# Rolled, software-pipelined attention loop: ordering of the value matmuls on TensorE against the evacuation of their PSUM bank

A Trainium2 kernel in raw Bass, reviewed for correctness before it was run.

## The reference

~~~python
import jax, jax.numpy as jnp
from jax import lax
import numpy as np
D_MODEL = 2048
BATCH = 1
SEQ = 256
DEPTH = 2
GRID_W = 64
Q_BLOCK = 128
NORM_EPS = 1e-6
ROPE_THETA = 10000.0
HEAD_DIM = 128
ATTN_HEADS = D_MODEL // (2 * HEAD_DIM)
ATTN_KV_HEADS = ATTN_HEADS // 4
ATTN_WIDTH = ATTN_HEADS * HEAD_DIM
KV_WIDTH = ATTN_KV_HEADS * HEAD_DIM
CONV_GROUPS = 8
CONV_WIDTH = D_MODEL // 2
CONV_K = 3
IN0_WIDTH = ATTN_WIDTH + 2 * KV_WIDTH + 3 * CONV_WIDTH
MIX0_WIDTH = ATTN_WIDTH + CONV_WIDTH
MLA_HEADS = D_MODEL // 128
MLA_NOPE = 128
MLA_ROPE = 64
MLA_V = 128
Q_LORA = 512
KV_LORA = 512
MLA_DOWN_WIDTH = Q_LORA + KV_LORA + MLA_ROPE
D_FF = 4 * D_MODEL
N_EVEN = (DEPTH + 1) // 2
N_ODD = DEPTH // 2
kernel_name = 'hybrid_gqa_shortconv_mla_encoder'
def rms_norm(x, g):
    xf = x.astype(jnp.float32)
    y = xf * lax.rsqrt(jnp.mean(xf * xf, axis=-1, keepdims=True) + NORM_EPS)
    return (y * g.astype(jnp.float32)).astype(x.dtype)
def axial_rope_angles(seq, rot_dim):
    rows = seq // GRID_W
    row = jnp.repeat(jnp.arange(rows, dtype=jnp.float32), GRID_W)
    col = jnp.tile(jnp.arange(GRID_W, dtype=jnp.float32), rows)
    axis_dim = rot_dim // 2
    inv_freq = ROPE_THETA ** (-jnp.arange(0, axis_dim, 2, dtype=jnp.float32) / axis_dim)
    ang = jnp.concatenate([row[:, None] * inv_freq, col[:, None] * inv_freq], axis=-1)
    return jnp.cos(ang), jnp.sin(ang)
def apply_rope(x, cos, sin):
    xf = x.astype(jnp.float32).reshape(x.shape[:-1] + (-1, 2))
    x1, x2 = xf[..., 0], xf[..., 1]
    out = jnp.stack([x1 * cos - x2 * sin, x1 * sin + x2 * cos], axis=-1)
    return out.reshape(x.shape).astype(x.dtype)
def gqa_attention(q, k, v):
    b, s, h, dh = q.shape
    kvh = k.shape[2]
    g = h // kvh
    nblk = s // Q_BLOCK
    qb = q.reshape(b, nblk, Q_BLOCK, kvh, g, dh).transpose(1, 0, 2, 3, 4, 5)
    scale = dh ** -0.5
    def block(q_blk):
        sc = jnp.einsum('bqkgd,bskd->bkgqs', q_blk, k).astype(jnp.float32) * scale
        p = jax.nn.softmax(sc, axis=-1).astype(v.dtype)
        return jnp.einsum('bkgqs,bskd->bqkgd', p, v)
    out = lax.map(block, qb)
    return out.transpose(1, 0, 2, 3, 4, 5).reshape(b, s, h * dh)
def mla_attention(q_nope, q_rope, k_nope, k_rope, v):
    b, s, h, dn = q_nope.shape
    dr = q_rope.shape[-1]
    nblk = s // Q_BLOCK
    qn = q_nope.reshape(b, nblk, Q_BLOCK, h, dn).transpose(1, 0, 2, 3, 4)
    qr = q_rope.reshape(b, nblk, Q_BLOCK, h, dr).transpose(1, 0, 2, 3, 4)
    scale = (dn + dr) ** -0.5
    def block(args):
        qn_blk, qr_blk = args
        sc = (jnp.einsum('bqhd,bshd->bhqs', qn_blk, k_nope)
              + jnp.einsum('bqhr,bsr->bhqs', qr_blk, k_rope)).astype(jnp.float32) * scale
        p = jax.nn.softmax(sc, axis=-1).astype(v.dtype)
        return jnp.einsum('bhqs,bshd->bqhd', p, v)
    out = lax.map(block, (qn, qr))
    return out.transpose(1, 0, 2, 3, 4).reshape(b, s, h * v.shape[-1])
def even_mixer(h, w_in, q_norm_g, k_norm_g, conv_w, w_out, cos, sin):
    b, s, _ = h.shape
    proj = h @ w_in
    o1 = ATTN_WIDTH
    o2 = o1 + KV_WIDTH
    o3 = o2 + KV_WIDTH
    o4 = o3 + CONV_WIDTH
    o5 = o4 + CONV_WIDTH
    q, k, v, gate_b, gate_c, u = jnp.split(proj, [o1, o2, o3, o4, o5], axis=-1)
    cos_h, sin_h = cos[:, None, :], sin[:, None, :]
    q = apply_rope(rms_norm(q.reshape(b, s, ATTN_HEADS, HEAD_DIM), q_norm_g), cos_h, sin_h)
    k = apply_rope(rms_norm(k.reshape(b, s, ATTN_KV_HEADS, HEAD_DIM), k_norm_g), cos_h, sin_h)
    v = v.reshape(b, s, ATTN_KV_HEADS, HEAD_DIM)
    attn = gqa_attention(q, k, v)
    conv_in = gate_c * u
    conv = lax.conv_general_dilated(
        conv_in, conv_w[:, None, :].astype(conv_in.dtype), window_strides=(1,), padding='SAME',
        dimension_numbers=('NWC', 'WIO', 'NWC'), feature_group_count=CONV_WIDTH)
    sconv = gate_b * conv
    return jnp.concatenate([attn, sconv], axis=-1) @ w_out
def odd_mixer(h, w_down, q_lat_g, kv_lat_g, w_uq, w_ukv, w_o, cos, sin):
    b, s, _ = h.shape
    lat = h @ w_down
    c_q, c_kv, k_rope = jnp.split(lat, [Q_LORA, Q_LORA + KV_LORA], axis=-1)
    q = (rms_norm(c_q, q_lat_g) @ w_uq).reshape(b, s, MLA_HEADS, MLA_NOPE + MLA_ROPE)
    q_nope, q_rope = q[..., :MLA_NOPE], q[..., MLA_NOPE:]
    q_rope = apply_rope(q_rope, cos[:, None, :], sin[:, None, :])
    k_rope = apply_rope(k_rope, cos, sin)
    kv = (rms_norm(c_kv, kv_lat_g) @ w_ukv).reshape(b, s, MLA_HEADS, MLA_NOPE + MLA_V)
    k_nope, v = kv[..., :MLA_NOPE], kv[..., MLA_NOPE:]
    attn = mla_attention(q_nope, q_rope, k_nope, k_rope, v)
    return attn @ w_o
def squared_relu_mlp(h, w_up, w_dn):
    return jnp.square(jax.nn.relu(h @ w_up)) @ w_dn
def setup_inputs(seed: int = 0) -> dict:
    key = jax.random.key(seed)
    ks = jax.random.split(key, 20)
    def w(k, shape, fan_in):
        return jax.random.normal(k, shape, jnp.float32) * (fan_in ** -0.5)
    def gain(k, shape):
        return 1.0 + 0.02 * jax.random.normal(k, shape, jnp.float32)
    return {
        'x': jax.random.normal(ks[0], (BATCH, SEQ, D_MODEL), jnp.float32),
        'even_norm_g': gain(ks[1], (N_EVEN, D_MODEL)),
        'even_w_in': w(ks[2], (N_EVEN, D_MODEL, IN0_WIDTH), D_MODEL),
        'even_q_norm_g': gain(ks[3], (N_EVEN, HEAD_DIM)),
        'even_k_norm_g': gain(ks[4], (N_EVEN, HEAD_DIM)),
        'even_conv_w': w(ks[5], (N_EVEN, CONV_K, CONV_WIDTH), CONV_K),
        'even_w_out': w(ks[6], (N_EVEN, MIX0_WIDTH, D_MODEL), MIX0_WIDTH),
        'odd_norm_g': gain(ks[7], (N_ODD, D_MODEL)),
        'odd_w_down': w(ks[8], (N_ODD, D_MODEL, MLA_DOWN_WIDTH), D_MODEL),
        'odd_q_lat_g': gain(ks[9], (N_ODD, Q_LORA)),
        'odd_kv_lat_g': gain(ks[10], (N_ODD, KV_LORA)),
        'odd_w_uq': w(ks[11], (N_ODD, Q_LORA, MLA_HEADS * (MLA_NOPE + MLA_ROPE)), Q_LORA),
        'odd_w_ukv': w(ks[12], (N_ODD, KV_LORA, MLA_HEADS * (MLA_NOPE + MLA_V)), KV_LORA),
        'odd_w_o': w(ks[13], (N_ODD, MLA_HEADS * MLA_V, D_MODEL), MLA_HEADS * MLA_V),
        'mlp_norm_g': gain(ks[14], (DEPTH, D_MODEL)),
        'mlp_w_up': w(ks[15], (DEPTH, D_MODEL, D_FF), D_MODEL),
        'mlp_w_down': w(ks[16], (DEPTH, D_FF, D_MODEL), D_FF),
        'final_norm_g': gain(ks[17], (D_MODEL,)),
    }
def reference(x, even_norm_g, even_w_in, even_q_norm_g, even_k_norm_g, even_conv_w, even_w_out,
              odd_norm_g, odd_w_down, odd_q_lat_g, odd_kv_lat_g, odd_w_uq, odd_w_ukv, odd_w_o,
              mlp_norm_g, mlp_w_up, mlp_w_down, final_norm_g):
    s = x.shape[1]
    cos_a, sin_a = axial_rope_angles(s, HEAD_DIM)
    cos_c, sin_c = axial_rope_angles(s, MLA_ROPE)
    h = x
    for layer in range(DEPTH):
        i = layer // 2
        if layer % 2 == 0:
            h = h + even_mixer(rms_norm(h, even_norm_g[i]), even_w_in[i], even_q_norm_g[i],
                               even_k_norm_g[i], even_conv_w[i], even_w_out[i], cos_a, sin_a)
        else:
            h = h + odd_mixer(rms_norm(h, odd_norm_g[i]), odd_w_down[i], odd_q_lat_g[i],
                              odd_kv_lat_g[i], odd_w_uq[i], odd_w_ukv[i], odd_w_o[i], cos_c, sin_c)
        h = h + squared_relu_mlp(rms_norm(h, mlp_norm_g[layer]), mlp_w_up[layer], mlp_w_down[layer])
    return rms_norm(h, final_norm_g)
_drawn_inputs = setup_inputs
def setup_inputs(seed=0):
    import zlib
    import numpy as np
    out = dict(_drawn_inputs(seed))
    spreads = {}
    factors = {'even_q_norm_g': 8.0,
     'even_k_norm_g': 8.0,
     'odd_norm_g': 8.0,
     'odd_q_lat_g': 8.0,
     'odd_kv_lat_g': 8.0,
     'final_norm_g': 2.831}
    for name, (base, spread) in spreads.items():
        noise = np.random.default_rng([zlib.crc32(name.encode()), seed]).standard_normal(out[name].shape)
        drawn = base * np.exp(spread * noise) if base else spread * noise
        out[name] = __import__('jax').numpy.asarray(drawn.astype(out[name].dtype))
    for name, factor in factors.items():
        out[name] = (out[name] * factor).astype(out[name].dtype)
    return out
~~~

## The kernel before

This version failed with a data race:

~~~text
PsumBankConflict: PSUM bank conflict (core 0): DVE READ(ps) and the earlier PE WRITE(ps) both use PSUM bank 6, partitions 0-31, and nothing orders them: the earlier instruction is PE instruction #965 and engine DVE is only synchronized with PE instructions through #951. Two engines may not access one 2048-byte PSUM bank within the same 32-partition quadrant at the same time, reads included and whether or not their bytes overlap (here partitions 0-127 on PE and 0-127 on DVE): the bank is one single-ported RAM per partition and the hardware does not arbitrate. On trn2 the NEFF runs to completion and NRT reports TRAINIUM_NC_ERROR_TYPE_PSUM_COLLISION (NRT_EXEC_COMPLETED_WITH_ERR, code 1004), a colliding read can return corrupted data and a colliding Activation or DVE write is mostly dropped; measured for every pairing of a PE write, an Activation read or write and a DVE read or write in one block, clean across quadrants and across banks. Order the two with a semaphore wait, or put them on different banks. (neuron-cc's scheduler fences such pairs, in a pass concourse does not run; Tile serializes the accesses to each PSUM bank.)
Prior Instruction I-2998 :  PE Matmult out=[dt.float32@ps_set+3072:[[4096, 128], [1, 256]]] in=[dt.float32@work_set+1792:[[3072, 128], [1, 256]], dt.float32@stage_set+1664:[[2048, 128], [1, 128]]] start_tensor_calc=False stop_tensor_calc=True tile_size=(128, 128) tile_position=(0, 0)  update:S[heads_out]++1
[cut]
~~~

Parts that the change does not touch are left out, as marked.

~~~python
from contextlib import ExitStack
import concourse.bass as bass
from concourse import mybir
from concourse.alu_op_type import AluOpType as ALU
ACT = mybir.ActivationFunctionType
F32 = mybir.dt.float32
F32R = mybir.dt.float32r
AX_X = mybir.AxisListType.X
P = 128
D = 2048
TOK = 2
T = TOK * P
KT = D // P
NORM_EPS = 1e-6
HEADS_A, KV_A, HD = 8, 2, 128
QK_A = (HEADS_A + KV_A) * HD
IN_A = 4608
B_AT, C_AT, U_AT = 1536, 2560, 3584
HEADS_C, NOPE, ROPE = 16, 128, 64
QH = NOPE + ROPE
LORA = 512
D_FF = 8192
UNIT = 2048
RAW = 4
SPLIT = 2
U_IN = 0
U_OUT = U_IN + 4 * (IN_A // 512)
U_UP = [0, 0]
U_DN = [0, 0]
U_UP[0] = U_OUT + KT
U_DN[0] = U_UP[0] + 4 * (D_FF // 512)
U_KR = U_DN[0] + D_FF // P
U_CKV = U_KR + 1
U_CQ = U_CKV + 4
U_QKV = U_CQ + 4
U_O = U_QKV + HEADS_C
U_UP[1] = U_O + KT
U_DN[1] = U_UP[1] + 4 * (D_FF // 512)
U_END = U_DN[1] + D_FF // P
K_OUT, K_DN0, K_O, K_DN1 = 0, KT, KT + D_FF // P, 2 * KT + D_FF // P
X_BEFORE = {"mix0": 0, "mlp0": 16, "mix1": 32, "lat": 48, "mlp1": 56}
STAGES = ["mix0", "mlp0", "mix1", "mlp1", "final"]
G_ROW = {"mix0": 0, "mlp0": 16, "mix1": 32, "mlp1": 48, "q_lat": 64, "kv_lat": 68, "taps": 72}
G_ROWS = 96
def at(c, it=None, per=0):
    return c if it is None else it * per + c
def landed_count(u, it=None, per=0):
    return at(16 * (u // RAW + 1), it, 16 * per // RAW)
def build(nc, A, out):
    ctx = ExitStack()
    with ctx:
        def sb(name, shape, dt=F32):
            return ctx.enter_context(nc.sbuf_tensor(name, shape, dt))
        def sem(name):
            return ctx.enter_context(nc.semaphore(name))
        ps = ctx.enter_context(nc.psum_tensor("ps", [P, 8 * 512], F32))
# ... lines 57 to 101 left out
        BT = [work[:, 2048 + 256 * i:2304 + 256 * i] for i in range(2)]
# ... lines 103 to 133 left out
        K_PHASES = {"out": (U_OUT, K_OUT, KT), "dn0": (U_DN[0], K_DN0, D_FF // P),
                    "o": (U_O, K_O, KT), "dn1": (U_DN[1], K_DN1, D_FF // P)}
        AFTER = {"mlp0": "out", "mix1": "dn0", "mlp1": "o", "final": "dn1"}
# ... lines 137 to 190 left out
        def _(act):
# ... lines 192 to 222 left out
            def sum_squares(s):
                for t in range(TOK):
                    if s or t:
                        act.wait_ge(squares, TOK * s + t)
                    nc.scalar.activation(work[:, 0:D], h[:, t, :], ACT.Square,
                                         accum_out=sumsq[:, s, t:t + 1]).then_inc(squares, 1)
            def k_major(name, src_ready, skip_next=False):
# ... lines 230 to 242 left out
                for j in range(n - 4, n):
                    if j + 2 < n:
                        jit(j + 2)
                        hi(u0 + j + 2)
                    elif j + 2 == n and not skip_next:
                        hi(u0 + n, cols=KT * ROPE if u0 + n == U_KR else UNIT)
            def attention(n, h0, latent):
# ... lines 250 to 279 left out
            def mlp_up(layer):
# ... lines 281 to 285 left out
                def block_pair(n, it=None, first=False):
                    for a in range(2):
                        u = u0 + 4 * (n + a)
                        for j in range(3):
                            hi(u + j + 2, it, 8)
                        if not (first and a == 0):
                            move(n + a - 1, it)
                        hi(u + 5, it, 8)
# ... lines 294 to 327 left out
            def latent_out(which, bank):
                nc.scalar.activation(lat[:, which, :, :].rearrange("p t c -> p (t c)"),
                                     ps[:, 512 * bank:512 * bank + 1024], ACT.Copy).then_inc(lat_out, 1)
                for t in range(TOK):
                    if which == 0 or t:
                        act.wait_ge(lat_sq, (2 if which == 0 else 0) + t)
                    nc.scalar.activation(work[:, 0:512], ps[:, 512 * (bank + t):512 * (bank + t) + 512],
# ... lines 335 to 387 left out
        def _(dve):
# ... lines 389 to 432 left out
            def k_major(name, skip_next=False):
# ... lines 434 to 445 left out
                for j in range(n - 4, n):
                    if j + 2 < n:
                        jit(j + 2)
                        lo(u0 + j + 2)
                    elif j + 2 == n and not skip_next:
                        lo(u0 + n, cols=KT * ROPE if u0 + n == U_KR else UNIT)
            def mlp_up(layer):
# ... lines 453 to 463 left out
            def attention(n, h0, latent):
# ... lines 465 to 470 left out
                def conv(m, it=None):
                    y = feat[:, bass.ds(at((8 + m) * T, it, 2 * T), T)]
                    dve.wait_ge(turned_dve, at(m + 1, it, 2))
                    def tap(k):
                        g = G_ROW["taps"] + 8 * k + m
                        return gains[:, bass.ds(at(g, it, 2), 1)] if it is not None else gains[:, g:g + 1]
                    src = cuT[:, m % 2, :]
                    nc.vector.tensor_scalar(y, src[:, 1:T + 1], tap(1), None, ALU.mult).then_inc(taps, 1)
# ... lines 479 to 486 left out
                                            ps[:, b:b + 512].rearrange("p (q c) -> p q c", q=2),
                                            AX_X, ALU.max, negate=True).then_inc(max_ready, 1)
                def normalise(m, it=None):
                    dve.wait_ge(exp_ready, at(h0 + m + 1, it, 2))
                    nc.vector.reciprocal(rrec[:, m % 2, :], rsum[:, m % 2, :]).then_inc(recip_ready, 1)
                    dve.wait_ge(recip_ready, at(h0 + m + 1, it, 2))
                    for q in range(2):
                        pr = prob[m % 2][:, q * T:(q + 1) * T]
                        ins = nc.vector.tensor_scalar(pr, pr, rrec[:, m % 2, q:q + 1], None, ALU.mult)
                    ins.then_inc(probs_ready, 1)
                def take(m, it=None):
                    dve.wait_ge(heads_out, at(h0 + m + 1, it, 2))
                    nc.vector.tensor_copy(feat[:, bass.ds(at(m * T, it, 2 * T), T)],
                                          ps[:, 3072:3328]).then_inc(heads_ready, 1)
                for m, it in turns(nc.vector, n):
                    if 0 <= m < n:
                        maxima(m, it)
                    if 0 <= m + 1 < n:
                        copies(m + 1, it)
                    if 0 <= m < n and not latent:
                        conv(m, it)
                    if 0 <= m < n:
                        normalise(m, it)
                    if 0 <= m - 2 < n:
                        take(m - 2, it)
            nc.vector.memset(cuT[:, :, :], 0.0).then_inc(consts_set, 1)
            lo(U_IN)
            dve.wait_ge(gains_ready, 1)
            turn_in("mix0")
            with nc.vector.Fori(0, IN_A // 512) as it:
                for j in range(4):
                    lo(U_IN + j + 2, it, 4)
            dve.wait_ge(consts_set, 1)
            attention(HEADS_A, 0, False)
            dve.wait_ge(conv_ready, 8)
            dve.wait_ge(heads_ready, HEADS_A)
            k_major("out")
            turn_in("mlp0")
            mlp_up(0)
            k_major("dn0")
            turn_in("mix1")
            lo(U_KR + 2)
            for j in range(4):
                lo(U_CKV + 2 + j)
            for j in range(3):
                lo(U_CQ + 2 + j)
            for i, (name, k0) in enumerate((("kv_lat", 0), ("q_lat", 4))):
                for k in range(4):
                    xs_low(k0 + k, X_BEFORE["lat"] + 4 * i + k + 1, 2048 + 1024 * i + k * T, G_ROW[name] + k)
            lo(U_CQ + 5, cols=8 * QH)
            with nc.vector.Fori(0, HEADS_C // 4) as it:
                for j in range(4):
                    lo(U_QKV + j + 2, it, 4, cols=UNIT)
            attention(HEADS_C, HEADS_A, True)
            dve.wait_ge(heads_ready, HEADS_A + HEADS_C)
            k_major("o")
            turn_in("mlp1")
            mlp_up(1)
            k_major("dn1", skip_next=True)
            dve.wait_ge(rms2_ready, 2)
            for n in range(4):
                residual("final", n)
            dve.wait_ge(g_landed, 16)
            dve.wait_ge(rms_ready, 5)
            for t in range(TOK):
                nc.vector.scalar_tensor_tensor(final[:, t, :], h[:, t, :], rms[:, 4, t:t + 1], g_final,
                                               ALU.mult, ALU.mult).then_inc(final_ready, 1)
        @block.tensor
        def _(pe):
            def three(dst, x_hi, x_lo, wh, wl, first, last):
                nc.tensor.matmul(dst, x_hi, wh, start=first, stop=False)
                nc.tensor.matmul(dst, x_hi, wl, start=False, stop=False)
                return nc.tensor.matmul(dst, x_lo, wh, start=False, stop=last)
            def n_unit(u, ks, bank, first, last, it=None, per=0, cols=512):
                pe.wait_ge(lo_split, at(u + 1, it, per))
                s = u % SPLIT
                for i, k in enumerate(ks):
                    c = slice(i * cols, (i + 1) * cols)
                    for t in range(TOK):
                        b = 512 * (bank + t)
                        tok = slice(t * P, (t + 1) * P)
                        ins = three(ps[:, b:b + cols], xs[:, k, 0, tok], xs[:, k, 1, tok],
                                    w_hi[:, s, c], w_lo[:, s, c],
                                    first and i == 0, last and i == len(ks) - 1)
                ins.then_inc(unit_used, 1)
            def n_block(u, bank, it=None, per=0, between=None):
                for j in range(4):
                    n_unit(u + j, range(4 * j, 4 * j + 4), bank, j == 0, j == 3, it, per)
                    if between:
                        between(j)
            def k_major(name, banks_free):
                u0, k0, n = K_PHASES[name]
                def unit(j, first, last, it=None, free=None):
                    u = u0 + j
                    pe.wait_ge(jit_lo, at(k0 + j + 1, it, 4))
                    pe.wait_ge(lo_split, at(u + 1, it, 4))
                    for c in range(4):
                        if free and c in free:
                            free[c](pe)
                        for t in range(TOK):
                            b = 1024 * c + 512 * t
                            tok = slice(t * P, (t + 1) * P)
                            w = slice(512 * c, 512 * c + 512)
                            ins = three(ps[:, b:b + 512], js[:, j % SPLIT, 0, tok], js[:, j % SPLIT, 1, tok],
                                        w_hi[:, u % SPLIT, w], w_lo[:, u % SPLIT, w], first, last)
                        ins.then_inc(bank_pass if c < 3 else unit_used, 1)
                for j in range(4):
                    unit(j, j == 0, False, free=banks_free if j == 0 else None)
                with nc.tensor.Fori(0, n // 4 - 2) as it:
                    for j in range(4):
                        unit(4 + j, False, False, it)
                for j in range(n - 4, n):
                    unit(j, False, j == n - 1)
            def turn_block(n):
                for k in range(4):
                    for t in range(TOK):
                        c = 512 * n + 128 * k
                        b = 1024 * n + T * k + P * t
                        ins = nc.tensor.transpose(ps[:, b:b + P], h[:, t, c:c + P], ident[:, :])
                ins.then_inc(h_turned, 1)
            def turn_in(name):
                s = STAGES.index(name)
                for n in range(4):
                    if s:
                        pe.wait_ge(h_ready, 4 * (s - 1) + n + 1)
                    if s == 0 and n == 3:
                        pe.wait_ge(gains_ready, 1)
                    turn_block(n)
            def mlp_up(layer):
                u0, f0 = U_UP[layer], 16 * layer
                def turn(n, it=None):
                    pe.wait_ge(hid_ready, at(f0 + n + 1, it, 2))
                    for k in range(4):
                        for t in range(TOK):
                            b = 2048 + T * k + P * t
                            ins = nc.tensor.transpose(ps[:, b:b + P], hid[:, 512 * t + P * k:512 * t + P * k + P],
                                                      ident[:, :])
                    ins.then_inc(hid_turned, 1)
                def block_pair(n, it=None, first=False):
                    for a in range(2):
                        n_block(u0 + 4 * (n + a), 2 * a, it, 8,
                                lambda j: turn(n + a - 1, it) if j == 2 and not (first and a == 0) else None)
                block_pair(0, first=True)
                with nc.tensor.Fori(0, D_FF // 1024 - 1) as it:
                    block_pair(2, it)
                turn(D_FF // 512 - 1)
            def attention(n, h0, latent):
                q0, k0, u0, b0 = 0, 512, 512, 1024
                def turn(m, it=None):
                    pe.wait_ge(staged, at(h0 + m + 1, it, 2))
                    if h0 + m:
                        pe.wait_ge(turned_act, at(h0 + m, it, 2))
                        pe.wait_ge(turned_dve, at(h0 + m, it, 2))
                    s = 768 * (m % 2)
                    for t in range(TOK):
                        if latent:
                            q = s + QH * t
                            nc.tensor.transpose(ps[:, P * t:P * t + P], stage[:, q:q + P], ident[:, :])
                            k = s + 2 * QH + P * t
                            nc.tensor.transpose(ps[:, T + P * t:T + P * t + P], stage[:, k:k + P], ident[:, :])
                            ins = nc.tensor.transpose(ps[0:ROPE, 512 + P * t:512 + P * t + P],
                                                      stage[:, q + P:q + QH], ident[:, :])
                        else:
                            for i, b in enumerate((0, 512, 2560)):
                                src = stage[:, s + T * i + P * t:s + T * i + P * t + P]
                                ins = nc.tensor.transpose(ps[:, b + P * t:b + P * t + P], src, ident[:, :])
                    ins.then_inc(heads_turned, 1)
                def scores(m, it=None):
                    pe.wait_ge(turned_act, at(h0 + m + 1, it, 2))
                    if latent:
                        pe.wait_ge(turned_dve, at(h0 + m + 1, it, 2))
                    if h0 + m >= 2:
                        pe.wait_ge(exp_ready, at(h0 + m - 1, it, 2))
                    for q in range(2):
                        b = 1024 + 512 * (m % 2) + T * q
                        tok = slice(P * q, P * q + P)
                        if latent:
                            nc.tensor.matmul(ps[:, b:b + T], qT[:, tok], knT, start=True, stop=False)
                            ins = nc.tensor.matmul(ps[:, b:b + T], qrT[:, tok], krT[:, :], start=False, stop=True)
                        else:
                            kv = m // 4
                            if it is not None:
                                keys = kT[:, bass.ds(at(0, it, T), T)]
                            else:
                                keys = kT[:, T * kv:T * kv + T]
                            ins = nc.tensor.matmul(ps[:, b:b + T], qT[:, tok], keys, start=True, stop=True)
                    ins.then_inc(scores_ready, 1)
                def turn_probs(m, it=None):
                    pe.wait_ge(probs_ready, at(h0 + m + 1, it, 2))
                    if h0 + m:
                        pe.wait_ge(probT_ready, at(h0 + m, it, 2))
                    for k in range(2):
                        for q in range(2):
                            b = 2048 + T * k + P * q
                            src = prob[m % 2][:, T * q + P * k:T * q + P * k + P]
                            ins = nc.tensor.transpose(ps[:, b:b + P], src, ident[:, :])
                    ins.then_inc(probs_turned, 1)
                def values(m, it=None):
                    pe.wait_ge(probT_ready, at(h0 + m + 1, it, 2))
                    pe.wait_ge(v_staged, at(h0 + m + 1, it, 2))
                    if h0 + m:
                        pe.wait_ge(heads_ready, at(h0 + m, it, 2))
                    for k in range(2):
                        v = 1536 + T * (m % 2) + P * k
                        ins = nc.tensor.matmul(ps[:, 3072:3328], stage[:, v:v + P], probT[:, T * k:T * k + T],
                                               start=(k == 0), stop=(k == 1))
                    ins.then_inc(heads_out, 1)
                for m, it in turns(nc.tensor, n):
                    if 0 <= m < n:
                        scores(m, it)
                    if 0 <= m + 1 < n:
                        turn(m + 1, it)
                    if 0 <= m - 2 < n:
                        values(m - 2, it)
                    if 0 <= m - 1 < n:
                        turn_probs(m - 1, it)
            pe.wait_ge(const_landed, 16 * 12)
            nc.tensor.transpose(ps[:, 3584:3584 + G_ROWS], gain_rows[:, :],
                                ident[0:G_ROWS, 0:G_ROWS]).then_inc(gains_turned, 1)
            pe.wait_ge(x_landed, 16 * TOK)
            turn_in("mix0")
            pe.wait_ge(xs_lo, KT)
            with nc.tensor.Fori(0, 3) as it:
                for b in range(3):
                    n_block(U_IN + 4 * b, 2 * b, it, 12)
            pe.wait_ge(qk_ready, 1)
            for g in range(KV_A):
                for t in range(TOK):
                    b = 3072 + T * g + P * t
                    c = HEADS_A * HD + HD * g
                    ins = nc.tensor.transpose(ps[:, b:b + P], projA[:, t, c:c + HD], ident[:, :])
            ins.then_inc(k_turned, 1)
            pe.wait_ge(mix_evac, IN_A // 512)
            pe.wait_ge(kT_ready, 1)
            attention(HEADS_A, 0, False)
            k_major("out", {0: lambda e: e.wait_ge(heads_ready, HEADS_A)})
            turn_in("mlp0")
            pe.wait_ge(xs_lo, X_BEFORE["mlp0"] + KT)
            mlp_up(0)
            k_major("dn0", {2: lambda e: e.wait_ge(feat_ready, 16)})
            turn_in("mix1")
            pe.wait_ge(xs_lo, X_BEFORE["mix1"] + KT)
            pe.wait_ge(lo_split, U_KR + 1)
            s = U_KR % SPLIT
            for t in range(TOK):
                for k in range(KT):
                    tok, c, b = slice(t * P, (t + 1) * P), slice(ROPE * k, ROPE * k + ROPE), 512 * (6 + t)
                    ins = three(ps[:, b:b + ROPE], xs[:, k, 0, tok], xs[:, k, 1, tok],
                                w_hi[:, s, c], w_lo[:, s, c], k == 0, k == KT - 1)
            ins.then_inc(unit_used, 1)
            n_block(U_CKV, 0)
            n_block(U_CQ, 2)
            def turn_latent(which, bank):
                pe.wait_ge(lat_out, 2 - which)
                for k in range(4):
                    for t in range(TOK):
                        b = 512 * bank + T * k + P * t
                        ins = nc.tensor.transpose(ps[:, b:b + P], lat[:, which, t, P * k:P * k + P], ident[:, :])
                ins.then_inc(lat_turned, 1)
            turn_latent(1, 4)
            pe.wait_ge(kr_out, 1)
            turn_latent(0, 6)
            pe.wait_ge(kr_roped, 1)
            pe.wait_ge(lat_sq, 2)
            for t in range(TOK):
                ins = nc.tensor.transpose(ps[0:ROPE, P * t:P * t + P], kr[:, t, :], ident[:, :])
            ins.then_inc(kr_turned, 1)
            pe.wait_ge(krT_ready, 1)
            pe.wait_ge(xs_lo, X_BEFORE["lat"] + 8)
            with nc.tensor.Fori(0, HEADS_C // 4) as it:
                for a in range(2):
                    u = U_QKV + 2 * a
                    n_unit(u, range(4), 4 * a, True, True, it, 4)
                    n_unit(u + 1, range(4, 8), 4 * a + 2, True, True, it, 4, cols=2 * QH)
            pe.wait_ge(q_out, HEADS_C // 2)
            attention(HEADS_C, HEADS_A, True)
            k_major("o", {0: lambda e: e.wait_ge(heads_ready, HEADS_A + HEADS_C)})
            turn_in("mlp1")
            pe.wait_ge(xs_lo, X_BEFORE["mlp1"] + KT)
            mlp_up(1)
            k_major("dn1", {2: lambda e: e.wait_ge(feat_ready, 32)})
        @block.gpsimd
        def _(pool):
            steps = [0]
            def step(ins):
                steps[0] += 1
                ins.then_inc(pool_step, 1)
                pool.wait_ge(pool_step, steps[0])
            def waited(it):
                if it is not None:
                    pool.sem_inc(pool_waited, 1)
            def inverse_rms(s):
                pool.wait_ge(squares, TOK * (s + 1))
                step(nc.gpsimd.tensor_scalar(meansq[:, s, :], sumsq[:, s, :], 1.0 / D, NORM_EPS,
                                             ALU.mult, ALU.add))
                nc.gpsimd.tensor_tensor(rms[:, s, :], meansq[:, s, :], half[:, 0:TOK],
                                        ALU.pow).then_inc(rms_ready, 1)
                if s in (1, 3):
                    pool.wait_ge(rms_ready, s + 1)
                    nc.gpsimd.tensor_tensor(rms2[:, s // 2, :], rms[:, s, :], rms[:, s, :],
                                            ALU.mult).then_inc(rms2_ready, 1)
            def attention(n, h0, latent):
                def stage_head(m, it=None):
                    if h0 + m >= 2:
                        pool.wait_ge(heads_turned, at(h0 + m - 1, it, 2))
                        waited(it)
                    s = 768 * (m % 2)
                    if latent:
                        nc.gpsimd.tensor_copy(stage[:, s:s + 2 * QH].rearrange("p (t c) -> p t c", t=2),
                                              qC[:, :, bass.ds(at(QH * m, it, 2 * QH), QH)])
                        nc.gpsimd.tensor_copy(stage[:, s + 2 * QH:s + 2 * QH + T]
                                              .rearrange("p (t c) -> p t c", t=2),
                                              kvC[:, :, bass.ds(at(2 * HD * m, it, 4 * HD), HD)]
                                              ).then_inc(staged, 1)
                    else:
                        def to(i):
                            return stage[:, s + T * i:s + T * i + T].rearrange("p (t c) -> p t c", t=2)
                        def of(c):
                            return projA[:, :, bass.ds(at(c + HD * m, it, 2 * HD), HD)]
                        nc.gpsimd.tensor_copy(to(0), of(0))
                        nc.gpsimd.tensor_tensor(to(1), of(C_AT), of(U_AT), ALU.mult)
                        nc.gpsimd.tensor_copy(to(2), of(B_AT)).then_inc(staged, 1)
                def stage_values(m, it=None):
                    if h0 + m >= 2:
                        pool.wait_ge(heads_out, at(h0 + m - 1, it, 2))
                        waited(it)
                    to = stage[:, 1536 + T * (m % 2):1536 + T * (m % 2) + T].rearrange("p (t c) -> p t c", t=2)
                    if latent:
                        src = kvC[:, :, bass.ds(at(2 * HD * m + HD, it, 4 * HD), HD)]
                    elif it is not None:
                        src = projA[:, :, bass.ds(at(QK_A, it, HD), HD)]
                    else:
                        src = projA[:, :, QK_A + HD * (m // 4):QK_A + HD * (m // 4) + HD]
                    nc.gpsimd.tensor_copy(to, src).then_inc(v_staged, 1)
                def gate(m, it=None):
                    y = feat[:, bass.ds(at((8 + m) * T, it, 2 * T), T)]
                    pool.wait_ge(taps, at(3 * m + 3, it, 6))
                    waited(it)
                    pool.wait_ge(turned_act, at(m + 1, it, 2))
                    waited(it)
                    nc.gpsimd.tensor_tensor(y, y, BT[m % 2], ALU.mult).then_inc(conv_ready, 1)
                stage_head(0)
                for m, it in turns(nc.gpsimd, n):
                    if 0 <= m + 2 < n and m >= -1:
                        stage_head(m + 2, it)
                    if 0 <= m < n:
                        stage_values(m, it)
                        if not latent:
                            gate(m, it)
            nc.gpsimd.memset(half[:, :], -0.5).then_inc(consts_set, 1)
            pool.wait_ge(consts_set, 2)
            inverse_rms(0)
            pool.wait_ge(mix_evac, 3)
            pool.wait_ge(const_landed, 16 * 12)
            x = projA[:, :, 0:QK_A].rearrange("p t (h c) -> p t h c", c=HD)
            sq = tmpA.rearrange("p (t h c) -> p t h c", t=TOK, c=HD)
            step(nc.gpsimd.tensor_tensor(sq, x, x, ALU.mult))
            w = HD // 2
            while w >= 1:
                step(nc.gpsimd.tensor_tensor(sq[:, :, :, 0:w], sq[:, :, :, 0:w], sq[:, :, :, w:2 * w], ALU.add))
                w //= 2
            step(nc.gpsimd.tensor_scalar(head_ms[:, :].rearrange("p (t h) -> p t h", t=TOK),
                                         sq[:, :, :, 0:1].rearrange("p t h o -> p t (h o)"),
                                         1.0 / HD, NORM_EPS, ALU.mult, ALU.add))
            step(nc.gpsimd.tensor_tensor(head_r[:, :, :].rearrange("p t h -> p (t h)"), head_ms[:, :],
                                         half[:, 0:20], ALU.pow))
            step(nc.gpsimd.tensor_scalar(head_r[:, :, 0:HEADS_A], head_r[:, :, 0:HEADS_A],
                                         float(HD) ** -0.5, None, ALU.mult))
            n_heads = HEADS_A + KV_A
            step(nc.gpsimd.tensor_tensor(x, x, head_r[:, :, :].unsqueeze(3).to_broadcast([P, TOK, n_heads, HD]),
                                         ALU.mult))
            for g, (a, b) in enumerate(((0, HEADS_A), (HEADS_A, n_heads))):
                gain = gqk[:, HD * g:HD * g + HD].unsqueeze(1).unsqueeze(1).to_broadcast([P, TOK, b - a, HD])
                step(nc.gpsimd.tensor_tensor(x[:, :, a:b, :], x[:, :, a:b, :], gain, ALU.mult))
            pairs = projA[:, :, 0:QK_A].rearrange("p t (h c two) -> p t h c two", c=HD // 2, two=2)
            hc = [P, TOK, n_heads, HD // 2]
            half_n = TOK * n_heads * HD // 2
            prod = [tmpA[:, 0:half_n], tmpA[:, half_n:2 * half_n], stage[:, 0:half_n], work[:, 0:half_n]]
            prod = [a.rearrange("p (t h c) -> p t h c", t=TOK, h=n_heads) for a in prod]
            cos, sin = (ropeA[:, i].unsqueeze(2).to_broadcast(hc) for i in range(2))
            even, odd = pairs[:, :, :, :, 0], pairs[:, :, :, :, 1]
            step(nc.gpsimd.tensor_tensor(prod[0], even, cos, ALU.mult))
            step(nc.gpsimd.tensor_tensor(prod[1], odd, sin, ALU.mult))
            step(nc.gpsimd.tensor_tensor(prod[2], even, sin, ALU.mult))
            step(nc.gpsimd.tensor_tensor(prod[3], odd, cos, ALU.mult))
            step(nc.gpsimd.tensor_tensor(even, prod[0], prod[1], ALU.subtract))
            step(nc.gpsimd.tensor_tensor(odd, prod[2], prod[3], ALU.add))
            nc.gpsimd.memset(head_ms[:, 0:1], 0.0).then_inc(qk_ready, 1)
            pool.wait_ge(mix_evac, IN_A // 512)
            attention(HEADS_A, 0, False)
            inverse_rms(1)
            inverse_rms(2)
            pool.wait_ge(kr_out, 1)
            krp = kr.rearrange("p t (c two) -> p t c two", two=2)
            cos_c, sin_c = rope_c[:, 0, :, :], rope_c[:, 1, :, :]
            for i, (part, f) in enumerate(((0, cos_c), (1, sin_c), (0, sin_c), (1, cos_c))):
                step(nc.gpsimd.tensor_tensor(kr_tmp[:, i], krp[:, :, :, part], f, ALU.mult))
            step(nc.gpsimd.tensor_tensor(krp[:, :, :, 0], kr_tmp[:, 0], kr_tmp[:, 1], ALU.subtract))
            nc.gpsimd.tensor_tensor(krp[:, :, :, 1], kr_tmp[:, 2], kr_tmp[:, 3], ALU.add).then_inc(kr_roped, 1)
            pool.wait_ge(lat_sq, 4)
            r = rms[:, 2, :]
# ... lines 888 to 927 left out
_INS = ["x", "even_norm_g", "even_w_in", "even_q_norm_g", "even_k_norm_g", "even_conv_w", "even_w_out",
# ... lines 929 to 939 left out
def kernel(**inputs):
# ... lines 941 to 946 left out
    def give(name, a):
        a = _np.ascontiguousarray(a)
        arrays[f"in_{name}_dram"] = a
        args[name] = nc.dram_tensor(f"in_{name}_dram", a.shape, _mybir.dt.from_np(a.dtype),
# ... lines 951 to 956 left out
    out = nc.dram_tensor("out_0_dram", (1, T, D), F32, kind="ExternalOutput").ap()
# ... lines 958 to 961 left out
~~~

## The change

The attention heads run as a software pipeline whose steady state is a hardware loop of two heads per trip. Each engine follows counted semaphores offset by `h0` and advanced by the trip register. The change makes the value matmuls of every looped head wait until VectorE has copied the previous head's result out of the shared PSUM region. In the first trip the register-valued wait is met at once, because its target is zero.

~~~diff
--- before.py
+++ after.py
@@ -683,9 +683,9 @@
                     ins.then_inc(probs_turned, 1)
                 def values(m, it=None):
                     pe.wait_ge(probT_ready, at(h0 + m + 1, it, 2))
                     pe.wait_ge(v_staged, at(h0 + m + 1, it, 2))
-                    if h0 + m:
+                    if h0 + m or it is not None:
                         pe.wait_ge(heads_ready, at(h0 + m, it, 2))
                     for k in range(2):
                         v = 1536 + T * (m % 2) + P * k
                         ins = nc.tensor.matmul(ps[:, 3072:3328], stage[:, v:v + P], probT[:, T * k:T * k + T],
~~~

## The check

The check is the build for the chip, then a run in the instruction-level simulator with its race detector on. The run must end, and the outputs must be finite and agree with the reference within bounds. The ways it can end:

A. it passes
B. a data race: two accesses to the same memory (SBUF, PSUM or DRAM) that nothing orders, a PSUM bank conflict among them
C. a semaphore race: a wait that different increments can meet, or an increment or clear that is not ordered with a wait and can change what the wait sees
D. deadlock or hang: instructions wait on each other for ever, whether the build finds the cycle, the simulator stops, or the run times out
E. NaN or inf turns up in an output or on the way
F. wrong values: finite, but they differ from the reference by more than the check allows
G. a read of memory that was never written or still holds another tile's data, or an access out of bounds
H. the build refuses the kernel: no space, an operand or instruction that the hardware rules do not allow, or a check of the builder such as low-precision accumulation
I. the chip stops the program with an error

## The review, before the run

**The reported conflict.** `values` writes `ps[:, 3072:3328]`, which is bank 6, and VectorE's `take` reads it. The Trainium skill's PSUM page forbids two engines in one bank and quadrant at once, so head m's matmuls must follow `take(m-1)`.

The shape of `turns` can be inferred. `keys` uses `at(0, it, T)` as the KV group, so for n=8 the loop body must be m=2,3 over two trips (heads 2,3 and then 4,5), with 6..9 peeled. `values(m - 2, it)` therefore runs in the loop with m=0 and m=1.

At `h0 = 0`, m=0 the old guard was false when the code was built. Head 2 in trip 1 then had no wait.

The instruction numbers agree. After the last matmul of `values(1)` come 4 transposes, 2 scores, 6 transposes and 2 matmuls, which is 14, and 951+14=965. The stationary operand at 1664 is 1536+128, an even head with k=1.

**The new wait.** `at(0, it, 2)` gives 0 in trip 0 and 2 in trip 1. `heads_ready` gets one increment per `take`, from VectorE only, so 2 means heads 0 and 1 are out. Epilogue heads 4..7 already wait for 4..7. In the latent call `h0` is 8, so the guard was always true there.

**Deadlock.** TensorE at step m waits in `values(m-2)` for `take(m-3)`, which VectorE runs at step m-1.
- That step needs `scores(m-1)`, `turn(m)` and `values(m-3)`, all issued in TensorE's step m-1.
- `normalise(m-1)` needs `exp` of m-1, which rests on the same step.
- Odd heads already had this wait, so no new cycle appears.

**Other build-time guards inside the loop.**
- `turn(m+1)` sees 3,4, so `if h0 + m` is true.
- `scores` sees 2,3, so `>= 2` is true. It waits `exp_ready` for m-1, which frees the score bank of head m-2.
- `turn_probs(m-1)` sees 1,2, so its `probT_ready` wait is present.
- `stage_head(m+2)` sees 4,5 and `stage_values` sees 2,3; both waits are present.
- `gate` waits `taps` at 3m+3 with 6 per trip, which matches three taps for each of two heads.

`values` was the only visible function whose loop index reached zero.

**Buffers.**
- `probT` is single. ScalarE rewrites it after `turn_probs(m)`, which follows `values(m-1)` in TensorE order. Even a missing explicit wait there would be covered by `probs_turned`.
- `prob`, `rsum` and `rrec` alternate by m%2. `max_ready(m)` follows `normalise(m-2)` on VectorE.
- The V halves of `stage` wait `heads_out >= h0+m-1`. Head 8 of the second call waits for 7, so head 6 is done.
- Latent `qrT`: VectorE runs `maxima(m)` before `copies(m+1)`, so the scores that read it have ended.

**Leaving the attention.** `k_major("out")` waits `heads_ready >= 8` before bank 0, which covers bank 6. Bank 4 is covered by `probT_ready` in `values(7)`. Banks 0, 1 and 5 are covered by `turned_act`, and by VectorE's order before `probs_ready`.

**Later phases.**
- MLP banks 0-3 alternate, and `turn(B-1)` waits `hid_ready` before block B+1 starts. Banks 4 and 5 are guarded by `feat_ready` at 16 and 32.
- The `xs_lo` totals 16, 32, 48, 56 and 72 match `X_BEFORE`.
- The split units chain without a gap: the input loop ends at `U_OUT + 1` and the QKV loop at `U_O + 1`.

**Build.** Looped odd heads already use three register-valued waits in `values`, so the added form is not new. Shapes and addresses are unchanged.

**Numerics.** Nothing in the arithmetic changes. The three-product hi/lo split and the softmax with its maximum subtracted are sound for the enlarged gains.

**Least trust.** The ScalarE half of `attention` and the latent loop deserve the least. ScalarE's code is not shown, and the previous run stopped in the first attention's loop, so the later phases have no evidence from that run. A similar guard there, or a bank reused in the QKV loop where TensorE waits only on `lo_split`, would appear as another race.

A 0.68, B 0.13, C 0.03, D 0.03, E 0.01, F 0.08, G 0.02, H 0.01, I 0.01

Forecast: A

## The result

The version passed the check.

## Why

**The repaired place.** `values` and `take` share `ps[:, 3072:3328]`, which is bank 6. TensorE writes it for head m, and VectorE copies it to `feat` and raises `heads_ready`. The matmuls of head m may start only after the copy of head m-1.

The earlier version emitted that wait under `if h0 + m:`, a test taken once, when the code is built. In the first attention `h0` is 0. `keys = kT[:, bass.ds(at(0, it, T), T)]` makes the trip number the KV group, so the rolled body must stand for heads 2,3 and then 4,5. `turns` is not printed, so this is inferred.

The call `values(m - 2, it)` in that body is then built with m = 0 and 1, and the text for m = 0 runs for head 0 and again for head 2. The skipped wait was right for head 0 and wrong for head 2.

**The failed run agrees.** Its stationary operand starts at `stage_set+1664`, which is 1536 + 128, so it is k = 1 of an even head. Head 0 has no earlier `take`, and the later even heads are peeled or belong to the latent call and keep their wait, so only head 2 fits.

From the last matmul of `values(1)` to that of `values(2)` come 4, 2, 6 and 2 TensorE operations. That makes 14, the distance from #951 to #965.

**Why the new line suffices.** `if h0 + m or it is not None:` emits the wait whenever a trip register exists. `at(0, it, 2)` is 0 in the first trip and 2 in the second. In the code shown only `take` raises `heads_ready`, once per head and in VectorE order, so a value of 2 means heads 0 and 1 have left bank 6.

Head 0's wait on zero is met at once. Its bank is already safe from the key transposes through `pe.wait_ge(kT_ready, 1)`. In the latent call `h0` is 8, so the guard was true already.

**Why it adds no cycle.** In TensorE's step m, `values(m-2)` waits for `take(m-3)`. VectorE runs that at the end of its step m-1, after work that, in the code shown, needs nothing from TensorE later than its step m-1. That work also needs `exp` from ScalarE, whose code is left out. The odd looped heads already carried the same wait.

**Slips that would have broken it (not run).**
- A `per` of 1 gives a target of 1 in the second trip. Head 2 could then overwrite bank 6 during `take(1)`.
- A target of `h0 + m + 1` deadlocks. TensorE would stop in `values(0)` ahead of its matmuls, and VectorE would stop in `take(0)` on `heads_out`, which those matmuls raise.

**The other guards.** Inside the rolled body `turn` is built with 3 and 4, `scores` with 2 and 3, `turn_probs` with 1 and 2, and `stage_head` with 4 and 5. Their conditions are all true, so none of these guards drops a wait.

**What decides it.** The two versions differ in one condition. One run stops on a bank 6 conflict and the other passes, so the missing wait was the cause and no later fault fails this check. The evidence does not show the ScalarE ordering line by line, because most of that code is left out above. It also does not show the cost of the added waits.

## On a chip

The Trainium skill's PSUM page says the hardware does not arbitrate a bank collision and ends with code 1004, so the chip needs this ordering as well. Its ScalarE page gives a measured `exp` error of up to 165 ULP, for inputs in [1,2). Nothing shown says whether the simulator reproduces that error, and agreement with the reference on a chip was not run.

## The review in hindsight

The forecast was right. The deciding step was to work out the trip shape from `keys`, see that `values` was built with m = 0 for both head 0 and head 2, and evaluate the new target as "0 in trip 0 and 2 in trip 1". Tying #951 and #965 together by counting 14 operations confirmed that the diff hit the reported access. Listing the build-time index of the other guards in the code shown then found no second copy of the fault there. The ScalarE half and part of VectorE's are left out, so the reading alone could not close that search.

There are three small flaws. "`values` was the only visible function whose loop index reached zero" is too wide: `take(m - 2, it)` also reaches zero, and is harmless because its wait has no guard.

For `prob`, the review ordered the reuse only against `normalise(m-2)`. TensorE's read in `turn_probs(m-2)` is also a reader. It is safe because it precedes `scores(m)` on TensorE.

The passage on leaving the attention omits banks 2 and 3. They are covered by `exp_ready` in `normalise(7)`, then `probs_ready` in `turn_probs(7)`.

## What to carry to other kernels

When a Python condition decides whether a wait is emitted inside a hardware loop, evaluate it for the index the body is built with, then ask whether the answer holds for every later trip. A guard that skips the first use drops the wait from every trip that shares that code. A register-valued target that starts at zero keeps the first trip free. For the later trips, check that its step per trip equals the semaphore's increments per trip. When one such guard is found wrong, list the built index of every other guard in the loop.
